# A change to a kernel

A Trainium2 kernel in raw Bass. Each change is traced through the code before it is run; then its result is given, and at the end why.

## The inputs

From the reference program:

~~~python
D_MODEL = 1024
BATCH = 1
SEQ = 256
DEPTH = 2
DEC_BATCH = 8
DEC_SEQ = 4
PAST_LEN = 2048
PAGE_SIZE = 128
D_MIX = D_MODEL
D_RET = D_MIX // 2
D_CONV = D_MIX - D_RET
N_RET_HEADS = 4
HEAD_DK = D_RET // N_RET_HEADS
HEAD_DV = D_RET // N_RET_HEADS
RET_CHUNK = 128
ROPE_BASE = 10000.0
CONV_WIDTH = 31
N_EXPERTS = 16
N_GROUPS = 4
EXPERTS_PER_GROUP = N_EXPERTS // N_GROUPS
TOP_K = 2
D_FF_EXPERT = D_MODEL
MOE_BLOCK = 128
N_MOD = 6
EPS = 1e-6
D_IN = 4 * D_RET + 2 * D_CONV
kernel_name = "hybrid_retention_conformer_grouped_moe_step"
_drawn_inputs = setup_inputs
def setup_inputs(seed: int = 0) -> dict:
    key = jax.random.key(seed)
    ks = jax.random.split(key, 24)
    L, D, E, F = DEPTH, D_MODEL, N_EXPERTS, D_FF_EXPERT
    def nrm(k, shape, s):
        return jax.random.normal(k, shape, jnp.float32) * s
    return {
        "x_prompt": nrm(ks[0], (BATCH, SEQ, D), 1.0),
        "x_sample": nrm(ks[1], (DEC_BATCH, DEC_SEQ, D), 1.0),
        "state_ret": nrm(ks[2], (L, DEC_BATCH, N_RET_HEADS, HEAD_DK, HEAD_DV), 0.5),
        "state_conv": nrm(ks[3], (L, DEC_BATCH, CONV_WIDTH - 1, D_CONV), 0.5),
        "c_prompt": nrm(ks[4], (BATCH, D), 1.0),
        "c_sample": nrm(ks[5], (DEC_BATCH, D), 1.0),
        "w_mod": nrm(ks[6], (L, D, N_MOD * D), 0.5 * D ** -0.5),
        "b_mod": nrm(ks[7], (L, N_MOD * D), 0.02),
        "g_mix_norm": 1.0 + nrm(ks[8], (L, D), 0.02),
        "w_in": nrm(ks[9], (L, D, D_IN), D ** -0.5),
        "w_conv": nrm(ks[10], (L, CONV_WIDTH, D_CONV), CONV_WIDTH ** -0.5),
        "b_conv": nrm(ks[11], (L, D_CONV), 0.02),
        "g_conv_ln": 1.0 + nrm(ks[12], (L, D_CONV), 0.02),
        "b_conv_ln": nrm(ks[13], (L, D_CONV), 0.02),
        "g_ret_gn": 1.0 + nrm(ks[14], (L, D_RET), 0.02),
        "w_out": nrm(ks[15], (L, D_MIX, D), D_MIX ** -0.5),
        "g_ffn_norm": 1.0 + nrm(ks[16], (L, D), 0.02),
        "w_router": nrm(ks[17], (D, E), D ** -0.5),
        "b_router": nrm(ks[18], (E,), 0.01),
        "w_exp_gate": nrm(ks[19], (L, E, D, F), D ** -0.5),
        "w_exp_up": nrm(ks[20], (L, E, D, F), D ** -0.5),
        "w_exp_down": nrm(ks[21], (L, E, F, D), F ** -0.5),
        "g_final": 1.0 + nrm(ks[22], (D,), 0.02),
    }
def setup_inputs(seed=0):
    import zlib
    import numpy as np
    out = dict(_drawn_inputs(seed))
    spreads = {}
    factors = {'g_conv_ln': 3.086,
     'b_conv_ln': 3.09,
     'g_ret_gn': 4.585,
     'g_final': 7.989,
     'b_router': 2.68}
    for name, (base, spread) in spreads.items():
        noise = np.random.default_rng([zlib.crc32(name.encode()), seed]).standard_normal(out[name].shape)
        drawn = base * np.exp(spread * noise) if base else spread * noise
        out[name] = __import__('jax').numpy.asarray(drawn.astype(out[name].dtype))
    for name, factor in factors.items():
        out[name] = (out[name] * factor).astype(out[name].dtype)
    return out
~~~

## The kernel

This version passes the check below. Parts that the changes do not touch are left out, as marked.

~~~python
import math
from contextlib import ExitStack
import numpy as np
import concourse.bass as bass
from concourse import mybir
L, D, SEQ, B, T_DEC = 2, 1024, 256, 8, 4
NS = B * T_DEC
T = SEQ + NS
P = 128
KC = D // P
TILES = [(0, P), (P, P), (2 * P, NS)]
H, DH = 4, 128
D_RET, D_CONV = 512, 512
CT = D_CONV // P
TAPS, HIST = 31, 30
PAST = 2048
E, GROUPS, EPG = 16, 4, 4
# ... lines 18 to 20 left out
NC = 1 + B
# ... lines 22 to 24 left out
UK = 2
UQ = KC // UK
FRING = HIST + SEQ
SRING = HIST + T_DEC
R_GMIX, R_GFFN, R_BMOD, R_BCONV, R_GCLN, R_BCLN, R_GRET, R_GFIN, NROWS = 0, 8, 16, 64, 68, 72, 76, 80, 88
M_SH1, M_SC1, M_GT1, M_SH2, M_SC2, M_GT2 = 0, 8, 16, 24, 32, 40
NMB = NMOD * KC
LG = [math.log(1.0 - 2.0 ** (-5.0 - h)) for h in range(H)]
CDEC_P = [math.exp(P * g) for g in LG]
CDEC_S = [math.exp(T_DEC * g) for g in LG]
CONST = [("ident", 128), ("tri", 128), ("ones", 128), ("fold", 2 * NC), ("decay", 4 * 128), ("sdecay", 4 * NS),
         ("cos", T), ("sin", T), ("qdec", 4 * (P + NS)), ("kdec", 12), ("smask", B), ("iota", 2 * BLK),
         ("ekey", E), ("gkey", GROUPS), ("valid", 3)]
COFF, _o = {}, 0
for _n, _w in CONST:
# ... lines 40 to 45 stand in the diff
    c["ident"] = np.eye(P)
    c["tri"] = (i[:, None] < i[None, :]).astype(float)
    c["ones"] = np.ones((P, P))
    fold = np.zeros((P, 2, NC))
    for r in range(P):
        if r % 32 < NC:
# ... lines 52 to 55 left out
    c["decay"] = np.stack([np.where(rel >= 0, np.exp(np.maximum(rel, 0) * g), 0.0) * scale for g in LG], 1).reshape(P, -1)
    s = np.arange(NS)
    srel = s[None, :] - s[:, None]
    same = (s[None, :] // T_DEC == s[:, None] // T_DEC) & (srel >= 0)
# ... lines 60 to 65 left out
    pos = np.concatenate([np.arange(SEQ), PAST + s % T_DEC]).astype(np.float32)
# ... lines 67 to 69 left out
    qi = np.concatenate([np.arange(P) + 1, s % T_DEC + 1])
    c["qdec"] = np.broadcast_to(np.stack([np.exp(qi * g) for g in LG]).reshape(1, -1), (P, 4 * (P + NS)))
    kd = np.zeros((P, 3, 4))
    for h, g in enumerate(LG):
        kd[:, 0, h] = kd[:, 1, h] = np.exp((P - 1 - i) * g) * scale
        kd[:NS, 2, h] = np.exp((T_DEC - 1 - s % T_DEC) * g) * scale
    c["kdec"] = kd.reshape(P, -1)
    sm = np.zeros((P, B))
    sm[s, s // T_DEC] = 1.0
# ... lines 79 to 86 left out
class Chain:
    def __init__(self, eng, sem):
        self.eng, self.sem, self.n = eng, sem, 0
    def link(self, ins):
        ins.then_inc(self.sem, 1)
        self.n += 1
        self.eng.wait_ge(self.sem, self.n)
def hybrid_step_kernel(nc, x_prompt, x_sample, state_ret, state_conv, c_prompt, c_sample, w_mod, b_mod, g_mix_norm,
# ... lines 95 to 100 left out
    with ctx:
# ... lines 102 to 104 left out
        xT = sb("xT", [P, KC, T])
        hT = sb("hT", [P, KC, T])
        big = sb("big", [P, KC, T])
        cst = sb("cst", [P, NCONST])
        vecT = sb("vecT", [P, L, NROWS])
        wcT = sb("wcT", [P, L, TAPS * CT])
        mod = sb("mod", [P, NMB, NC])
        wr = sb("wr", [P, KC, E])
        brow = sb("brow", [P, E])
        condT = sb("condT", [P, KC, 32])
        stat = sb("stat", [P, 2, T])
# ... lines 116 to 121 left out
        qm = sb("qm", [P, H, B * NS])
# ... lines 123 to 125 left out
        ps = ctx.enter_context(nc.psum_tensor("ps", [P, 8, 512], f32))
# ... lines 127 to 143 left out
        x_tok = cut("setup", 3, D)
        c_tok = cut("setup", D)
        c_sig = cut("setup", D)
        vrows = cut("setup", L, P)
        wcrows = cut("setup", L, P)
# ... lines 149 to 152 left out
        cT = cut("mix", CT, T)
# ... lines 154 to 161 left out
        vmask = cut("mix", D)
# ... lines 163 to 165 left out
        cbt = arena[:, used["mix"] - D - H * P - 1024:used["mix"] - D - H * P] \
            .rearrange("p (a b) -> p a b", a=2)
        cbt_start = used["mix"] - D - H * P - 1024
# ... lines 169 to 173 left out
        vc = proj[:, 8:12, 0:SEQ].rearrange("p h (c e) -> p h c e", c=2)
        head_mean, smp_mean = rt[:, 15, 0:3 * H].rearrange("p (a h) -> p a h", a=3), rt[:, 15, 3 * H:3 * H + 1]
        S_a = big[:, :, :].rearrange("p a b -> p (a b)")[:, 0:2 * B * DH]
# ... lines 177 to 182 left out
        h2tok = cut("moe", 3, D)
# ... lines 184 to 193 left out
        selw = cut("moe", 3, 2 * BLK)
        selw1 = cut("moe", 3, 2 * BLK)
        selT = cut("moe", T)
        assert used["moe"] <= cbt_start
# ... lines 198 to 213 stand in the diff
        tick = sem("tick")
        mix_over, layer_done = sem("mix_over"), sem("layer_done")
        mix_names = """h_scaled h2_scaled var_ready rstd_ready sh_ready hs_ready h_ready cb_trans cb_copied pad_ready
        inproj_done z_sig a_ready proj_copied conv_ready sconv_ready a_trans atok_copied atok_stored hist_stored rot_ready
# ... lines 218 to 227 left out
        S = {n: sem(n) for n in mix_names + moe_names}
# ... lines 229 to 233 left out
        V = type("Signals", (), S)
# ... lines 235 to 237 left out
        SETUP = [0 if s >= G_CONV * UQ else 1 for s in range(NSLOT)]
        PRE = [3 if s >= UQ else 2 for s in range(NSLOT)]
# ... lines 240 to 244 left out
        def _(sp):
            mod_v = w_mod.rearrange("l (q k p) c -> l q p k c", q=UQ, p=P)
            in_v = w_in.rearrange("l (q k p) c -> l q p k c", q=UQ, p=P)
            out_v = w_out.rearrange("l (q k p) c -> l q p k c", q=UQ, p=P)
            exp_v = [w.rearrange("l e (q k p) c -> (l e) q p k c", q=UQ, p=P) for w in (w_exp_gate, w_exp_up, w_exp_down)]
            for row, n, src in ((R_GMIX, 8, g_mix_norm), (R_GFFN, 8, g_ffn_norm), (R_BMOD, NMB, b_mod), (R_BCONV, 4, b_conv),
                                (R_GCLN, 4, g_conv_ln), (R_BCLN, 4, b_conv_ln), (R_GRET, 4, g_ret_gn)):
# ... lines 252 to 258 stand in the diff
                    sp.wait_ge(freed[s], 1)
                    sp.sem_inc(tick, 1)
                    sp.dma_start(ring[:, s], mod_v[0, q, :, :, (1 - j) * D:(2 - j) * D]).then_inc(loaded[s], 16)
            blk = sp.alloc_register("blocks_before")
            sp.reg_mov(blk, 0)
            def conv_load(layer, uses):
                for q in range(UQ):
                    s = G_CONV * UQ + q
                    sp.wait_ge(freed[s], uses(s))
                    sp.sem_inc(tick, 1)
                    sp.dma_start(ring[:, s], in_v[layer, q, :, :, 2 * D:3 * D]).then_inc(loaded[s], 16)
            conv_load(0, lambda s: 1)
            for l in range(L):
                b0 = sp.snap(blk)
                for j in (G_QK, G_VG):
                    for q in range(UQ):
                        s = j * UQ + q
                        sp.wait_ge(freed[s], unit_uses(s, l, 0, b0))
                        sp.sem_inc(tick, 1)
                        sp.dma_start(ring[:, s], in_v[l, q, :, :, j * D:(j + 1) * D]).then_inc(loaded[s], 16)
                def mod_load(group, k, layer, part):
                    for q in range(UQ):
                        s = group * UQ + q
                        sp.wait_ge(freed[s], unit_uses(s, l, k, b0))
                        sp.sem_inc(tick, 1)
                        sp.dma_start(ring[:, s], mod_v[layer, q, :, :, part * D:(part + 1) * D]).then_inc(loaded[s], 16)
# ... lines 285 to 287 left out
                for q in range(UQ):
                    s = 2 * UQ + q
                    sp.wait_ge(freed[s], unit_uses(s, l, 2, b0))
                    sp.sem_inc(tick, 1)
                    sp.dma_start(ring[:, s], out_v[l, q]).then_inc(loaded[s], 16)
                mod_load(1, 2, l, 5)
                with sp.Fori(0, E) as e:
                    b = sp.snap(blk)
                    for j in range(3):
                        for q in range(UQ):
                            s = j * UQ + q
                            sp.wait_ge(freed[s], unit_uses(s, l, PRE[s], b))
                            sp.sem_inc(tick, 1)
                            sp.dma_start(ring[:, s], exp_v[j][bass.ds(l * E + e, 1), q]
                                         .rearrange("a p k c -> (a p) k c")).then_inc(loaded[s], 16)
# ... lines 303 to 305 left out
                if l < L - 1:
                    b1 = sp.snap(blk)
                    for j in range(2):
                        for q in range(UQ):
                            s = j * UQ + q
                            sp.wait_ge(freed[s], unit_uses(s, l, PRE[s], b1))
                            sp.sem_inc(tick, 1)
                            sp.dma_start(ring[:, s], mod_v[l + 1, q, :, :, (1 - j) * D:(2 - j) * D]).then_inc(loaded[s], 16)
# ... lines 314 to 316 left out
            sp.dma_start(yp[:, :, 0:512], x_tok[:, 0:2, 0:512]).then_inc(y_out, 16)
            sp.wait_ge(fin_cd, 1)
            sp.dma_start(yp[:, 0, 512:D], x_tok[:, 0, 512:D]).then_inc(y_out, 16)
            sp.wait_ge(fin_cp, 4)
            sp.dma_start(yp[:, 1, 512:D], x_tok[:, 1, 512:D]).then_inc(y_out, 16)
            sp.wait_ge(fin_cd, 2)
            sp.dma_start(y_sample.rearrange("b t d -> (b t) d"), x_tok[0:NS, 2, :]).then_inc(y_out, 16)
            sp.wait_ge(y_out, 64)
        @block.tensor
        def _(pe):
            def mm(out, lhsT, rhs, start, stop):
                return nc.tensor.matmul(out, lhsT, rhs, start=start, stop=stop, skip_group_check=True)
            def tr(out, in_, n):
                return nc.tensor.transpose(out, in_, ident[0:n, 0:n])
            nn = pe.alloc_register("block_count")
# ... lines 332 to 364 stand in the diff
                    pe.wait_ge(loaded[s], loads(s))
                    for kk in range(UK):
                        for nh in range(2):
                            t = 32 * (kk * 2 + nh)
                            last = mm(ps[t:t + 32, bank, :], condT[:, q * UK + kk, :], ring[:, s, kk, nh * 512:nh * 512 + 512],
                                      q == 0, q == UQ - 1)
                    last.then_inc(freed[s], 1)
            def mod_folds(bank, c0, src):
                for m in range(4):
                    last = mm(ps[:, bank, c0 + m * 2 * NC:c0 + (m + 1) * 2 * NC], src[:, m * P:(m + 1) * P], C("fold"), True, True)
                return last
            def mod_turn(bank, src):
                for m in range(4):
                    last = tr(ps[:, bank, m * P:(m + 1) * P], src[:, m * P:(m + 1) * P], P)
                return last
# ... lines 380 to 388 stand in the diff
                pe.wait_ge(cb_loaded, l * 16 + 16)
                for ct in range(CT):
                    for r in range(2):
                        last = tr(ps[:, 4 + ct // 2, (ct % 2) * 240 + r * 120:(ct % 2) * 240 + r * 120 + 120],
                                  cbt[0:120, r, ct * P:(ct + 1) * P], 120)
                    last.then_inc(V.cb_trans, 1)
                n = 0
# ... lines 396 to 404 stand in the diff
                                pe.wait_ge(V.proj_copied, n - 4 - 8 + 1)
                            elif n % 2 == 0:
                                pe.wait_ge(V.a_ready, (n - 4) // 2 + 1)
                            else:
                                pe.wait_ge(V.z_sig, (n - 4) // 2 + 1)
                        for k in range(KC):
                            if n == 0:
# ... lines 412 to 417 stand in the diff
                                last.then_inc(freed[g * UQ + k // UK], 1)
                            if n in (8, 16) and k == 0:
                                last.then_inc(freed[(G_CONV if n == 8 else G_QK) * UQ + UQ - 1], 1)
                        last.then_inc(V.inproj_done, 1)
                        n += 1
                        if n == 20:
# ... lines 424 to 426 left out
                            feature_sum(6, cT, CT).then_inc(V.ln_sum, 1)
                        if n == 22:
                            pe.wait_ge(V.proj_copied, 12)
                            for t, bank in enumerate((7, 4, 5)):
                                t0, m = TILES[t]
                                for h in range(H):
                                    last = tr(ps[0:m, bank, h * P:(h + 1) * P], proj[:, 8 + h, t0:t0 + m], P)
                                last.then_inc(V.v_trans, 1)
                    if g == G_QK:
                        pe.wait_ge(V.a_ready, 4)
                        pe.wait_ge(V.cb_copied, 4)
                        for ct in range(CT):
                            tr(ps[0:HIST, 4, ct * P:(ct + 1) * P], fullv[:, ct, FRING - HIST:FRING], P)
                        for ct in range(CT):
                            last = tr(ps[0:NS, 5, ct * P:(ct + 1) * P], rtmp[:, ct, :], P)
# ... lines 442 to 445 left out
                for c in range(2):
                    for h in range(H):
                        last = mm(ps[:, 4 + c, h * P:(h + 1) * P], proj[:, 4 + h, c * P:(c + 1) * P], proj[:, h, c * P:(c + 1) * P],
                                  True, True)
                        if c == 0 and h == 0:
                            last.then_inc(freed[G_VG * UQ + UQ - 1], 1)
                    last.then_inc(V.score_done, 1)
                for h in range(H):
                    last = mm(ps[0:NS, 0, h * NS:(h + 1) * NS], proj[:, 4 + h, SEQ:T], proj[:, h, SEQ:T], True, True)
                last.then_inc(V.score_done, 1)
                pe.wait_ge(V.ln_centered, 1)
                mod_slab(6, 2, layer_load(1))
                pe.drain().then_inc(V.mod2_done, 1)
                pe.wait_ge(V.v_copied, 3)
                for t, bank in enumerate((2, 7, 0)):
                    if t == 2:
                        pe.wait_ge(V.sc_ready, 3)
                    t0, m = TILES[t]
# ... lines 464 to 472 left out
                feature_sum(1, lnsq, CT).then_inc(V.ln_var, 1)
# ... lines 474 to 531 left out
                for s in range(2 * UQ, 3 * UQ):
                    pe.wait_ge(loaded[s], layer_load(2)(s))
# ... lines 534 to 563 left out
                feature_sum(7, sq2, KC, arrived=V.norm2_sq).then_inc(V.norm2_sum, 1)
# ... lines 565 to 627 left out
                with pe.Fori(0, E) as e:
                    nsub = pe.value_load(nsubi[0:1, bass.ds(e, 1)], min_val=1, max_val=MAXSUB)
                    with pe.Fori(0, nsub):
                        pe.reg_add(nn, nn, 1)
                        def unit(s):
                            pe.wait_ge(loaded[s], l * (16 * LOADS[s]) + e * 16 + 16 * (SETUP[s] + PRE[s] + 1))
# ... lines 634 to 674 left out
                        for k in range(KC):
# ... lines 676 to 679 left out
                            if k % UK == UK - 1 and k < KC - 1:
# ... lines 681 to 687 left out
                if l < L - 1:
                    mod_slab(2, 0, layer_load(PRE[0] + E))
                    pe.drain().then_inc(mod_done, 1)
                pe.wait_ge(V.x_end, 4)
                combine(3).then_inc(V.last_comb, 1)
                if l < L - 1:
                    pe.wait_ge(mod_evac, 2 * l + 3)
                    mod_turn(2, gs).then_inc(fold_done, 1)
                for i, c in enumerate(CHUNKS):
                    pe.wait_ge(V.next_sq, i + 1)
                    last = mm(ps[:, 6, 0:T], ones, big[:, c, :], i == 0, i == KC - 1)
                last.then_inc(x_summed, 1)
                if l < L - 1:
                    mod_slab(3, 1, layer_load(PRE[UQ] + E))
                    pe.drain().then_inc(mod_done, 1)
                    pe.wait_ge(mod_evac, 2 * l + 4)
                    mod_turn(3, hs).then_inc(fold_done, 1)
                pe.sem_inc(layer_done, 1)
            pe.wait_ge(mix_open, L + 1)
            n = 0
            for hf in range(2):
                for k in range(4):
                    pe.wait_ge(fin_y, 4 * hf + k + 1)
                for t, (t0, m) in enumerate(TILES):
                    for k in range(4):
                        last = tr(ps[0:m, n, k * P:(k + 1) * P], hT[:, hf * 4 + k, t0:t0 + m], P)
# ... lines 714 to 716 left out
        def _(act):
            def a(out, in_, f=ACT.Copy, **kw):
                return nc.scalar.activation(out, in_, f, **kw)
            def shifted(sh, scaled, done):
                for k in range(KC):
                    act.wait_ge(scaled, k + 1)
                    a(hT[:, k, 0:SEQ], hT[:, k, 0:SEQ], ACT.Identity, bias=mod[:, sh + k, 0:1]).then_inc(done, 1)
            def root(buf):
# ... lines 725 to 745 stand in the diff
            for l in range(L):
                act.wait_ge(mix_open, l + 1)
                vec = vecT[:, l, :]
                act.wait_ge(V.var_ready, 1)
                root(stat[:, 1, :])
# ... lines 751 to 753 left out
                for ct in range(CT):
# ... lines 755 to 758 left out
                for i in range(4):
# ... lines 760 to 762 left out
                    a(zsig[:, i % 2, :], ps[:, (2 * i + 1) % 4, 0:T], ACT.Sigmoid).then_inc(V.z_sig, 1)
                for n in range(16):
                    act.wait_ge(V.inproj_done, 8 + n + 1)
                    a(proj[:, n, :], ps[:, n % 4, 0:T]).then_inc(V.proj_copied, 1)
                    if n == 13:
                        for t, bank in enumerate((7, 4, 5)):
                            m = TILES[t][1]
# ... lines 770 to 780 left out
                a(lnsq, cT, ACT.Square).then_inc(V.ln_sq, 1)
                act.wait_ge(V.proj_copied, 16)
                a(gsig, proj[:, 12:16, :], ACT.Sigmoid).then_inc(V.g_sig, 1)
                act.wait_ge(V.st_done, 1)
                act.wait_ge(V.cb_trans, CT)
                a(s1, ps[:, 3, :]).then_inc(V.s1_copied, 1)
                def square_head(h):
                    act.wait_ge(V.o_done, h + 1)
                    a(gn_sq[:, h, :], ps[:, HEAD_BANK[h], 0:T], ACT.Square).then_inc(V.gn_sq, 1)
# ... lines 790 to 812 left out
                for k in range(KC):
                    act.wait_ge(V.x_mid, k + 1)
                    a(sq2[:, k, :], xT[:, k, :], ACT.Square).then_inc(V.norm2_sq, 1)
# ... lines 816 to 837 left out
                with act.Fori(0, nb) as n:
                    act.wait_ge(V.gate_done, n + 1)
                    act.sem_inc(freed[UQ - 1], 1)
                    a(gs, ps[:, 2, :], ACT.Sigmoid).then_inc(V.sig_done, 1)
# ... lines 842 to 846 left out
                    act.sem_inc(freed[3 * UQ - 1], 1)
                    a(ysb, ps[:, 0, :]).then_inc(V.y_copied, 1)
                act.wait_ge(mix_open, l + 2)
                def evac_next(j):
                    act.wait_ge(mod_done, 2 * l + 3 + j)
                    a((gs, hs)[j], ps[:, 2 + j, :]).then_inc(mod_evac, 1)
                for i, c in enumerate(CHUNKS):
                    act.wait_ge(V.x_end, i + 1)
                    a(big[:, c, :], xT[:, c, :], ACT.Square).then_inc(V.next_sq, 1)
                    if i == 5 and l < L - 1:
                        evac_next(0)
                if l < L - 1:
                    evac_next(1)
                act.sem_inc(layer_done, 1)
            act.wait_ge(mix_open, L + 1)
            act.wait_ge(fin_rs, 2)
            a(stat[:, 1, :], stat[:, 1, :], ACT.Sqrt).then_inc(fin_rs, 1)
            for n, (hf, t) in enumerate(((0, 0), (0, 1), (0, 2), (1, 1))):
                m = TILES[t][1]
                act.wait_ge(fin_tr, 3 * hf + t + 1)
                a(x_tok[0:m, t, hf * 512:hf * 512 + 512], ps[0:m, 3 * hf + t, :]).then_inc(fin_cp, 1)
        @block.vector
        def _(dve):
            v = nc.vector
            def bc(ap2, n):
                return ap2.unsqueeze(1).to_broadcast([ap2.shape[0], n, ap2.shape[1]])
# ... lines 873 to 886 stand in the diff
                v.reciprocal(dst, dst).then_inc(V.var_ready, 1)
            def modulated(ch, bank, sh, sca, nth, scaled):
                smp = hT[:, :, SEQ:T].rearrange("p k (b t) -> p k b t", b=B)
                xs = xT[:, :, SEQ:T].rearrange("p k (b t) -> p k b t", b=B)
                v.tensor_tensor(smp, xs, mod[:, sca:sca + KC, 1:NC].unsqueeze(3).to_broadcast([P, KC, B, T_DEC]), ALU.mult)
                inverse_var(ch, stat[:, 1, :], ps[:, bank, 0:T], D)
                dve.wait_ge(V.rstd_ready, nth)
                ch.link(v.tensor_tensor(hT[:, :, SEQ:T], hT[:, :, SEQ:T], bc(stat[:, 1, SEQ:T], KC), ALU.mult))
                v.tensor_tensor(smp, smp, mod[:, sh:sh + KC, 1:NC].unsqueeze(3).to_broadcast([P, KC, B, T_DEC]), ALU.add)
                for k in range(KC):
                    v.scalar_tensor_tensor(hT[:, k, 0:SEQ], xT[:, k, 0:SEQ], mod[:, sca + k, 0:1], stat[:, 1, 0:SEQ],
                                           ALU.mult, ALU.mult).then_inc(scaled, 1)
            def add_gated(ch, bank_of, gt, arrived, done, blocks):
                for m in blocks:
                    dve.wait_ge(arrived, m + 1)
                    src = ps[:, bank_of(m), :]
                    v.tensor_tensor(rtmp[:, m, :].rearrange("p (b t) -> p b t", b=B), src[:, SEQ:T].rearrange("p (b t) -> p b t", b=B),
                                    bl(mod[:, gt + m, 1:NC], T_DEC), ALU.mult).then_inc(V.dchain, 1)
                    ch.n += 1
                    v.scalar_tensor_tensor(xT[:, m, 0:SEQ], src[:, 0:SEQ], mod[:, gt + m, 0:1], xT[:, m, 0:SEQ],
                                           ALU.mult, ALU.add)
                    dve.wait_ge(V.dchain, ch.n)
                    v.tensor_tensor(xT[:, m, SEQ:T], xT[:, m, SEQ:T], rtmp[:, m, :], ALU.add).then_inc(done, 1)
            for l in range(L):
# ... lines 911 to 913 left out
                vec, wc = vecT[:, l, :], wcT[:, l, :]
                def add_mod_bias(fold, j):
                    o = mod[:, j * KC:(j + 1) * KC, :].rearrange("p (n m) c -> p n m c", n=2)
                    bm = vec[:, R_BMOD + j * KC:R_BMOD + (j + 1) * KC].rearrange("p (n m) -> p n m", n=2)
                    src = fold.rearrange("p (m n c) -> p n m c", m=4, n=2)
                    return v.tensor_tensor(o, src, bm.unsqueeze(3).to_broadcast([P, 2, 4, NC]), ALU.add)
                def turned(bank, kk):
                    return ps[:, bank, :].rearrange("p (m k n c) -> p m k n c", m=4, k=2, n=2)[:, :, kk, :, 0:NC]
                def add_turned(bank, j):
                    o = mod[:, j * KC:(j + 1) * KC, :].rearrange("p (n m) c -> p m n c", n=2)
                    bm = vec[:, R_BMOD + j * KC:R_BMOD + (j + 1) * KC].rearrange("p (n m) -> p m n", n=2)
                    ch.link(v.tensor_tensor(o, turned(bank, 0), bm.unsqueeze(3).to_broadcast([P, 4, 2, NC]), ALU.add))
                    return v.tensor_tensor(o, turned(bank, 1), o, ALU.add)
# ... lines 927 to 940 stand in the diff
                    if k == 2:
                        dve.wait_ge(fold_done, 2 * l + 2)
                        add_turned(3, 0).then_inc(V.sh_ready, 1)
                        dve.wait_ge(V.sh_ready, 1)
                        v.tensor_tensor(smp, smp, mod[:, M_SH1:M_SH1 + KC, 1:NC].unsqueeze(3).to_broadcast([P, KC, B, T_DEC]), ALU.add) \
                            .then_inc(V.hs_ready, 1)
# ... lines 947 to 952 stand in the diff
                    dve.wait_ge(V.inproj_done, 2 * i + 1)
                    v.tensor_tensor(fullv[:, i, HIST:FRING], src[:, 0:SEQ], zsig[:, i % 2, 0:SEQ], ALU.mult)
                    v.tensor_tensor(rtmp[:, i, :], src[:, SEQ:T], zsig[:, i % 2, SEQ:T], ALU.mult)
                    v.tensor_tensor(fullv[:, i, FRING:].rearrange("p (b w) -> p b w", b=B)[:, :, HIST:],
                                    src[:, SEQ:T].rearrange("p (b t) -> p b t", b=B),
                                    zsig[:, i % 2, SEQ:T].rearrange("p (b t) -> p b t", b=B), ALU.mult).then_inc(V.a_ready, 1)
                    dve.wait_ge(V.a_ready, i + 1)
                tap_done = [0] * CT
                def conv_tap(ct, tap):
                    wcol = wc[:, tap * CT + ct:tap * CT + ct + 1]
                    src = fullv[:, ct, tap:tap + SEQ]
                    if tap == 0:
                        ins = v.tensor_scalar(cT[:, ct, 0:SEQ], src, wcol, vec[:, R_BCONV + ct:R_BCONV + ct + 1], ALU.mult, ALU.add)
                    else:
                        dve.wait_ge(V.dchain, tap_done[ct])
                        ins = v.scalar_tensor_tensor(cT[:, ct, 0:SEQ], src, wcol, cT[:, ct, 0:SEQ], ALU.mult, ALU.add)
# ... lines 969 to 981 left out
                rest = [[(ct, tap) for tap in range(start, TAPS)] for ct, start in ((0, 21), (1, 16), (2, 8), (3, 0))]
                for n in range(TAPS):
# ... lines 984 to 1009 left out
                v.tensor_tensor(cT, cT, bc(stat[:, 0, :], CT), ALU.subtract).then_inc(V.ln_centered, 1)
# ... lines 1011 to 1018 left out
                for c in range(2):
                    dve.wait_ge(V.score_done, c + 1)
                    v.tensor_tensor(sc[:, c, :], ps[:, 4 + c, :], C("decay"), ALU.mult).then_inc(V.sc_ready, 1)
# ... lines 1022 to 1059 left out
                v.tensor_tensor(cT, cT, bc(stat[:, 1, :], CT), ALU.mult).then_inc(V.ln_scaled, 1)
# ... lines 1061 to 1071 left out
                for j in range(2):
                    add_mod_bias(ps[:, 6, j * 128:j * 128 + KC * NC], 2 + j).then_inc(V.mod2_added, 1)
# ... lines 1074 to 1102 left out
                dve.wait_ge(in_wr, 32)
# ... lines 1104 to 1197 left out
                with dve.Fori(0, nb) as n:
# ... lines 1199 to 1222 left out
                    dve.sem_inc(freed[2 * UQ - 1], 1)
# ... lines 1224 to 1231 left out
                xs = xT[:, :, SEQ:T].rearrange("p k (b t) -> p k b t", b=B)
                ech.link(v.tensor_tensor(racc, racc, mod[:, M_GT2:M_GT2 + KC, 1:NC].unsqueeze(3).to_broadcast([P, KC, B, T_DEC]), ALU.mult))
                ech.link(v.tensor_tensor(xs, xs, racc, ALU.add))
                for i, c in enumerate(CHUNKS):
                    dve.wait_ge(V.last_comb, i // 2 + 1)
                    src = ps[:, PAIR_BANKS[i // 2][i % 2], :]
                    v.tensor_tensor(rtmp[:, c, :].rearrange("p (b t) -> p b t", b=B), src[:, SEQ:T].rearrange("p (b t) -> p b t", b=B),
                                    bl(mod[:, M_GT2 + c, 1:NC], T_DEC), ALU.mult).then_inc(V.echain, 1)
                    ech.n += 1
                    v.scalar_tensor_tensor(xT[:, c, 0:SEQ], src[:, 0:SEQ], mod[:, M_GT2 + c, 0:1], xT[:, c, 0:SEQ], ALU.mult, ALU.add)
                    dve.wait_ge(V.echain, ech.n)
                    v.tensor_tensor(xT[:, c, SEQ:T], xT[:, c, SEQ:T], rtmp[:, c, :], ALU.add).then_inc(V.x_end, 1)
                dve.sem_inc(layer_done, 1)
            dve.wait_ge(mix_open, L + 1)
            dve.wait_ge(x_summed, L + 1)
            v.tensor_scalar(stat[:, 1, :], ps[:, 6, 0:T], 1.0 / D, EPS, ALU.mult, ALU.add).then_inc(fin_rs, 1)
            dve.wait_ge(fin_rs, 1)
            v.reciprocal(stat[:, 1, :], stat[:, 1, :]).then_inc(fin_rs, 1)
            dve.wait_ge(fin_rs, 3)
            for k in range(KC):
                v.scalar_tensor_tensor(hT[:, k, :], xT[:, k, :], vecT[:, 0, R_GFIN + k:R_GFIN + k + 1], stat[:, 1, :],
                                       ALU.mult, ALU.mult).then_inc(fin_y, 1)
            for t in (0, 2):
                m = TILES[t][1]
                dve.wait_ge(fin_tr, 3 + t + 1)
                v.tensor_copy(x_tok[0:m, t, 512:D], ps[0:m, 3 + t, :]).then_inc(fin_cd, 1)
        @block.gpsimd
# ... lines 1259 to 1264 stand in the diff
            pool.wait_ge(rows_copied, 2)
# ... lines 1266 to 1271 stand in the diff
                rets_v = ret_s.rearrange("l b h d e -> l h d b e")
                def state(h):
                    return S_h[h].rearrange("p (b e) -> p b e", b=B)
                def dstate(v5, h):
# ... lines 1276 to 1278 left out
                pool.wait_ge(V.cb_copied, CT)
                pool.wait_ge(V.a_ready, CT)
                pc = Chain(pool, V.pchain)
                win = fullv[:, :, FRING:].rearrange("p c (b w) -> p c b w", b=B)
                slot = cprod.rearrange("p (k c s) -> p k c s", k=8, c=CT)
                flat = cprod.rearrange("p (k w) -> p k w", k=8)
                csum = cpsum.rearrange("p (c s) -> p c s", c=CT)
                for rnd in range(4):
                    for k in range(8):
                        tap = rnd * 8 + k
                        if tap < TAPS:
                            last = gp.tensor_tensor(slot[:, k].rearrange("p c (b t) -> p c b t", b=B), win[:, :, :, tap:tap + T_DEC],
                                                    wc[:, tap * CT:(tap + 1) * CT].unsqueeze(2).unsqueeze(3)
                                                    .to_broadcast([P, CT, B, T_DEC]), ALU.mult)
                        else:
                            last = gp.tensor_copy(slot[:, k], vec[:, R_BCONV:R_BCONV + CT].unsqueeze(2).to_broadcast([P, CT, NS]))
# ... lines 1295 to 1302 left out
                gp.tensor_tensor(cT[:, :, SEQ:T], csum, slot[:, 0], ALU.add).then_inc(V.sconv_ready, 1)
                pool.wait_ge(V.atok_copied, 2)
                pool.dma_start(conv_p[l, 0], atok[0:HIST, 0, :]).then_inc(V.atok_stored, 16)
                for b in range(B):
                    pool.dma_start(conv_s[l, b, HIST - T_DEC:HIST, :],
                                   atok[b * T_DEC:(b + 1) * T_DEC, 1, :]).then_inc(V.hist_stored, 16)
# ... lines 1309 to 1319 left out
                for i, h in enumerate(STATE_ORDER):
                    if i >= 2:
                        pool.wait_ge(V.snew_done, i - 1)
                    gp.tensor_tensor(vmasks[i % 2][0:NS, :].rearrange("p (b e) -> p b e", b=B),
                                     vt[0:NS, 2, h * P:(h + 1) * P].unsqueeze(1).to_broadcast([NS, B, DH]),
                                     C("smask")[0:NS].unsqueeze(2).to_broadcast([NS, B, DH]), ALU.mult).then_inc(V.vmask_ready, 1)
# ... lines 1326 to 1360 left out
~~~

## The check

Each version is built for the chip and then run in the instruction-level simulator with its race detector on. The run must end, and the outputs must be finite and agree with the reference within bounds. A version can fail by a data race, a semaphore race, a deadlock, NaN or inf, wrong values, a read of memory that it has not written, or a refusal by the build. The simulator fills memory that was never written with NaN and refuses most reads of bytes that still belong to an earlier tile.

## Change 1, to the kernel above

~~~diff
--- before.py
+++ after.py
@@ -40,6 +40,7 @@
     COFF[_n] = (_o, _w)
     _o += _w
 NCONST = _o
+NFIRST = COFF["decay"][0]
 def constants():
     c = {}
     i = np.arange(P)
@@ -198,16 +199,18 @@
         HEAD_BANK, VAR_BANK, OUT_BANK = (4, 5, 2, 0), (7, 3, 1, 3), (7, 6, 4, 5)
         STATE_BANKS = ((0, 1), (2, 3))
         STATE_ORDER = (2, 3, 0, 1)
+        X_BANK = (4, 5, 7, 3)
         PAIR_BANKS = ((6, 7), (0, 5), (1, 4), (0, 5))
         CHUNKS = [c for j in range(4) for c in (j, 4 + j)]
         def sem(name):
             return ctx.enter_context(nc.semaphore(name))
         loaded = [sem(f"unit_loaded{s}") for s in range(NSLOT)]
         freed = [sem(f"unit_freed{s}") for s in range(NSLOT)]
-        in_const, in_x, in_c, in_rows, in_wr = (sem(n) for n in ("in_const", "in_x", "in_c", "in_rows", "in_wr"))
-        (cpad, c_sigd, c_act, c_trans, cond_ready, x_trans, x_copied, rows_trans, rows_copied, mod_done, mod_evac,
+        in_first, in_const, in_x, in_c, in_rows, in_taps, in_wr = (sem(n) for n in (
+            "in_first", "in_const", "in_x", "in_c", "in_rows", "in_taps", "in_wr"))
+        (cpad, cond_step, x_trans, x_copied, x_squared, rows_trans, rows_copied, mod_done, mod_evac,
          fold_done) = (sem(n) for n in (
-             "cpad", "c_sigd", "c_act", "c_trans", "cond_ready", "x_trans", "x_copied", "rows_trans", "rows_copied",
+             "cpad", "cond_step", "x_trans", "x_copied", "x_squared", "rows_trans", "rows_copied",
              "mod_done", "mod_evac", "fold_done"))
         mix_open, moe_open, y_out, fin_cp = (sem(n) for n in ("mix_open", "moe_open", "y_out", "fin_cp"))
         cb_loaded, routed, x_summed = sem("cb_loaded"), sem("routed"), sem("x_summed")
@@ -252,7 +255,6 @@
                 sp.dma_start(vrows[row:row + n, :, :], src.rearrange("l (r p) -> r l p", p=P)).then_inc(in_rows, 16)
             for l in range(L):
                 sp.dma_start(vrows[R_GFIN:R_GFIN + 8, l, :], g_final.rearrange("(r p) -> r p", p=P)).then_inc(in_rows, 16)
-            sp.dma_start(wcrows[0:TAPS * CT, :, :], w_conv.rearrange("l t (c p) -> (t c) l p", p=P)).then_inc(in_rows, 16)
             for j in range(2):
                 for q in range(UQ):
                     s = j * UQ + q
@@ -332,33 +334,31 @@
             taken = pe.alloc_register("chunks_taken")
             for s in range(NSLOT):
                 pe.sem_inc(freed[s], 1)
-            pe.wait_ge(in_const, 16)
-            pe.wait_ge(c_act, 1)
-            for k in range(KC):
-                last = tr(ps[:, 2, k * 16:k * 16 + NC], c_tok[0:NC, k * P:(k + 1) * P], NC)
-            last.then_inc(c_trans, 1)
-            pe.wait_ge(in_rows, 16 * 10)
-            for l in range(L):
-                tr(ps[:, 0, l * P:l * P + NROWS], vrows[0:NROWS, l, :], NROWS)
-                last = tr(ps[:, 1, l * P:l * P + TAPS * CT], wcrows[0:TAPS * CT, l, :], TAPS * CT)
-            last.then_inc(rows_trans, 1)
-            pe.wait_ge(in_x, 48)
-            for k in range(KC):
-                if k >= 2:
-                    pe.wait_ge(x_copied, k - 1)
-                for t0, n in TILES:
-                    last = tr(ps[:, 6 + k % 2, t0:t0 + n], x_tok[0:n, t0 // P, k * P:(k + 1) * P], n)
-                last.then_inc(x_trans, 1)
             def feature_sum(bank, src, n, width=T, arrived=None):
                 for k in range(n):
                     if arrived:
                         pe.wait_ge(arrived, k + 1)
                     last = mm(ps[:, bank, 0:width], ones, src[:, k, :], k == 0, k == n - 1)
                 return last
-            pe.wait_ge(x_copied, KC + 1)
-            feature_sum(6, big, KC).then_inc(x_summed, 1)
-            pe.wait_ge(cond_ready, 1)
-            pe.wait_ge(rows_copied, 2)
+            pe.wait_ge(in_first, 16)
+            pe.wait_ge(cond_step, 2)
+            for k in range(KC):
+                last = tr(ps[:, 2, k * 16:k * 16 + NC], c_tok[0:NC, k * P:(k + 1) * P], NC)
+            last.then_inc(cond_step, 1)
+            pe.wait_ge(in_x, 48)
+            for k in range(KC):
+                if k >= 4:
+                    pe.wait_ge(x_copied, k - 3)
+                for t0, n in TILES:
+                    last = tr(ps[:, X_BANK[k % 4], t0:t0 + n], x_tok[0:n, t0 // P, k * P:(k + 1) * P], n)
+                last.then_inc(x_trans, 1)
+            pe.wait_ge(in_rows, 16 * 9)
+            for l in range(L):
+                last = tr(ps[:, 0, l * P:l * P + NROWS], vrows[0:NROWS, l, :], NROWS)
+            last.then_inc(rows_trans, 1)
+            feature_sum(6, big, KC, arrived=x_squared).then_inc(x_summed, 1)
+            pe.wait_ge(cond_step, 4)
+            pe.wait_ge(rows_copied, 1)
             def mod_slab(bank, j, loads):
                 for q in range(UQ):
                     s = j * UQ + q
@@ -380,9 +380,14 @@
             for j in range(2):
                 mod_slab(j, j, lambda s: 16)
                 pe.drain().then_inc(mod_done, 1)
+                if j == 0:
+                    pe.wait_ge(in_taps, 16)
+                    pe.wait_ge(x_copied, KC)
+                    for l in range(L):
+                        last = tr(ps[:, 7, l * P:l * P + TAPS * CT], wcrows[0:TAPS * CT, l, :], TAPS * CT)
+                    last.then_inc(rows_trans, 1)
                 pe.wait_ge(mod_evac, j + 1)
                 mod_turn(2 + j, modS[:, j, :]).then_inc(fold_done, 1)
-            pe.wait_ge(x_copied, KC)
             pe.wait_ge(in_wr, 32)
             for l in range(L):
                 pe.wait_ge(mix_open, l + 1)
@@ -396,9 +401,6 @@
                 def layer_load(k):
                     return lambda s: l * (16 * LOADS[s]) + 16 * (SETUP[s] + k + 1)
                 for g, cols in ((G_CONV, [0, 4, 1, 5, 2, 6, 3, 7]), (G_QK, range(8)), (G_VG, range(8))):
-                    for q in range(UQ):
-                        s = g * UQ + q
-                        pe.wait_ge(loaded[s], layer_load(0)(s))
                     for m in cols:
                         if n >= 4:
                             if n - 4 >= 8:
@@ -412,6 +414,9 @@
                                 if k == 0:
                                     pe.wait_ge(V.hs_ready, 1)
                                 pe.wait_ge(V.h_ready, k + 1)
+                            if m == cols[0] and k % UK == 0:
+                                s = g * UQ + k // UK
+                                pe.wait_ge(loaded[s], layer_load(0)(s))
                             last = mm(ps[:, n % 4, 0:T], ring[:, g * UQ + k // UK, k % UK, m * P:(m + 1) * P], hT[:, k, :],
                                       k == 0, k == KC - 1)
                             if m == cols[-1] and k % UK == UK - 1 and k < KC - 1:
@@ -725,21 +730,18 @@
                 a(buf, buf, ACT.Sqrt).then_inc(V.rstd_ready, 1)
             act.dma_start(c_tok[0:1, :], c_prompt).then_inc(in_c, 16)
             act.dma_start(c_tok[1:NC, :], c_sample).then_inc(in_c, 16)
-            act.dma_start(cst[:, :], consts).then_inc(in_const, 16)
+            act.dma_start(cst[:, 0:NFIRST], consts[:, 0:NFIRST]).then_inc(in_first, 16)
             act.dma_start(x_tok[:, 0:2, :], x_prompt[0].rearrange("(r p) d -> p r d", p=P)).then_inc(in_x, 16)
             act.dma_start(x_tok[0:NS, 2, :], x_sample.rearrange("b t d -> (b t) d")).then_inc(in_x, 32)
-            act.dma_start(wr[:, :, :], w_router.rearrange("(k p) e -> p k e", p=P)).then_inc(in_wr, 16)
-            act.dma_start(brow[:, :], b_router.partition_broadcast(P)).then_inc(in_wr, 16)
+            act.dma_start(cst[:, NFIRST:], consts[:, NFIRST:]).then_inc(in_const, 16)
             act.wait_ge(in_c, 32)
-            a(c_sig[0:NC, :], c_tok[0:NC, :], ACT.Sigmoid).then_inc(c_sigd, 1)
-            act.wait_ge(c_trans, 1)
+            a(c_sig[0:NC, :], c_tok[0:NC, :], ACT.Sigmoid).then_inc(cond_step, 1)
+            act.wait_ge(cond_step, 3)
             act.wait_ge(cpad, 1)
-            a(condT[:, :, 0:NC], ps[:, 2, 0:KC * 16].rearrange("p (k c) -> p k c", k=KC)[:, :, 0:NC]).then_inc(cond_ready, 1)
+            a(condT[:, :, 0:NC], ps[:, 2, 0:KC * 16].rearrange("p (k c) -> p k c", k=KC)[:, :, 0:NC]).then_inc(cond_step, 1)
             for k in range(0, KC):
-                act.wait_ge(x_trans, k + 1)
-                a(xT[:, k, :], ps[:, 6 + k % 2, 0:T]).then_inc(x_copied, 1)
-            act.wait_ge(x_copied, KC)
-            a(big[:, :, :], xT[:, :, :], ACT.Square).then_inc(x_copied, 1)
+                act.wait_ge(x_copied, k + 1)
+                a(big[:, k, :], xT[:, k, :], ACT.Square).then_inc(x_squared, 1)
             for j in range(2):
                 act.wait_ge(mod_done, j + 1)
                 a(modS[:, j, :], ps[:, j, :]).then_inc(mod_evac, 1)
@@ -873,14 +875,15 @@
             def bl(ap2, n):
                 return ap2.unsqueeze(2).to_broadcast([ap2.shape[0], ap2.shape[1], n])
             v.memset(condT[:, :, :], 0.0).then_inc(cpad, 1)
-            v.memset(qm[:, :, :], 0.0)
-            dve.wait_ge(c_sigd, 1)
-            v.tensor_tensor(c_tok[0:NC, :], c_tok[0:NC, :], c_sig[0:NC, :], ALU.mult).then_inc(c_act, 1)
+            dve.wait_ge(cond_step, 1)
+            v.tensor_tensor(c_tok[0:NC, :], c_tok[0:NC, :], c_sig[0:NC, :], ALU.mult).then_inc(cond_step, 1)
+            for k in range(KC):
+                dve.wait_ge(x_trans, k + 1)
+                v.tensor_copy(xT[:, k, :], ps[:, X_BANK[k % 4], 0:T]).then_inc(x_copied, 1)
             dve.wait_ge(rows_trans, 1)
             v.tensor_copy(vecT[:, :, :], ps[:, 0, 0:L * P].rearrange("p (l r) -> p l r", l=L)[:, :, 0:NROWS]).then_inc(rows_copied, 1)
-            v.tensor_copy(wcT[:, :, :], ps[:, 1, 0:L * P].rearrange("p (l r) -> p l r", l=L)[:, :, 0:TAPS * CT]).then_inc(rows_copied, 1)
-            dve.wait_ge(rows_copied, 2)
-            dve.wait_ge(in_const, 16)
+            v.memset(qm[:, :, :], 0.0)
+            dve.wait_ge(rows_copied, 1)
             dve.wait_ge(x_copied, KC)
             def inverse_var(ch, dst, src, n):
                 ch.link(v.tensor_scalar(dst, src, 1.0 / n, EPS, ALU.mult, ALU.add))
@@ -927,14 +930,18 @@
                 def scale_to_gain(sca, gain):
                     return v.scalar_tensor_tensor(mod[:, sca:sca + KC, :], mod[:, sca:sca + KC, :], 1.0,
                                                   bl(vec[:, gain:gain + KC], NC), ALU.add, ALU.mult)
+                if l == 0:
+                    dve.wait_ge(x_summed, 1)
+                    inverse_var(ch, stat[:, 1, :], ps[:, 6, 0:T], D)
                 dve.wait_ge(fold_done, 2 * l + 1)
                 ch.link(add_turned(2, 1))
                 ch.link(scale_to_gain(M_SC1, R_GMIX))
                 smp = hT[:, :, SEQ:T].rearrange("p k (b t) -> p k b t", b=B)
                 v.tensor_tensor(smp, xT[:, :, SEQ:T].rearrange("p k (b t) -> p k b t", b=B),
                                 mod[:, M_SC1:M_SC1 + KC, 1:NC].unsqueeze(3).to_broadcast([P, KC, B, T_DEC]), ALU.mult)
-                dve.wait_ge(x_summed, l + 1)
-                inverse_var(ch, stat[:, 1, :], ps[:, 6, 0:T], D)
+                if l > 0:
+                    dve.wait_ge(x_summed, l + 1)
+                    inverse_var(ch, stat[:, 1, :], ps[:, 6, 0:T], D)
                 dve.wait_ge(V.rstd_ready, 1)
                 ch.link(v.tensor_tensor(hT[:, :, SEQ:T], hT[:, :, SEQ:T], bc(stat[:, 1, SEQ:T], KC), ALU.mult))
                 for k in range(KC):
@@ -947,6 +954,11 @@
                     v.scalar_tensor_tensor(hT[:, k, 0:SEQ], xT[:, k, 0:SEQ], mod[:, M_SC1 + k, 0:1], stat[:, 1, 0:SEQ],
                                            ALU.mult, ALU.mult).then_inc(V.h_scaled, 1)
                 v.memset(fullv[:, :, 0:HIST], 0.0).then_inc(V.pad_ready, 1)
+                if l == 0:
+                    dve.wait_ge(in_const, 16)
+                    dve.wait_ge(rows_trans, 2)
+                    v.tensor_copy(wcT[:, :, :], ps[:, 7, 0:L * P].rearrange("p (l r) -> p l r", l=L)[:, :, 0:TAPS * CT]).then_inc(rows_copied, 1)
+                    dve.wait_ge(rows_copied, 2)
                 def gate_in(i):
                     dve.wait_ge(V.z_sig, i + 1)
                     src = ps[:, (2 * i) % 4, :]
@@ -1259,6 +1271,9 @@
         def _(pool):
             gp = nc.gpsimd
             hist_v = state_conv.rearrange("l b t c -> l (b t) c").rearrange("l (r p) c -> l p r c", p=120)
+            pool.dma_start(wcrows[0:TAPS * CT, :, :], w_conv.rearrange("l t (c p) -> (t c) l p", p=P)).then_inc(in_taps, 16)
+            pool.dma_start(wr[:, :, :], w_router.rearrange("(k p) e -> p k e", p=P)).then_inc(in_wr, 16)
+            pool.dma_start(brow[:, :], b_router.partition_broadcast(P)).then_inc(in_wr, 16)
             pool.dma_start(cbt[0:120, :, :], hist_v[0]).then_inc(cb_loaded, 16)
             pool.sem_inc(mix_open, 1)
             pool.sem_inc(moe_open, 1)
@@ -1266,6 +1281,7 @@
             for l in range(L):
                 vec, wc = vecT[:, l, :], wcT[:, l, :]
                 pool.wait_ge(x_summed, l + 1)
+                pool.wait_ge(V.hs_ready, 1)
                 pool.dma_start(conv_s[l, :, 0:HIST - T_DEC, :].rearrange("b t c -> b (t c)"),
                                state_conv[l, :, T_DEC:HIST, :].rearrange("b t c -> b (t c)")).then_inc(V.hist_stored, 16)
                 ret_v = state_ret.rearrange("l b h d e -> l h d b e")
~~~

### Trace

1. Hunks in order.
- `NFIRST = COFF["decay"][0]`: a column split of `cst`.
- Declarations: `X_BANK = (4, 5, 7, 3)`; semaphores `in_first`, `in_taps`, `cond_step` and `x_squared` arrive; `c_sigd`, `c_act`, `c_trans` and `cond_ready` go.
- SP: the `wcrows` load leaves.
- PE setup: new order; x through banks 4, 5, 7, 3; rows in bank 0; feature sum in bank 6 by chunk.
- PE mod loop: taps transposed into bank 7; the later `x_copied` wait goes.
- PE in-projection: `loaded` waits move into the k loop.
- ACT setup: `cst` in two DMAs; the router loads leave; ACT squares by chunk and no longer copies x.
- DVE setup: copies x; the `qm` memset moves; `wcT` copy removed here.
- DVE layer: variance earlier for l = 0; `wcT` copied from bank 7 after the pad memset.
- Pool: loads `wcrows`, `wr`, `brow`; an extra `hs_ready` wait.

2. Constants. Offsets: ident 0, tri 128, ones 256, fold 384 with width 2*9 = 18, so `NFIRST` = 402. COFF entries are `(_o, _w)`, so `[0]` is the offset. PE's early reads are ident and ones, and fold also lies below 402; PE waits `in_first` 16. Could anyone read columns 402 and up too early? DVE waits `in_const` 16 before its second `rows_copied` increment and before `gate_in(0)`. Pool's loop starts behind `rows_copied` 2. PE passes n = 4 only with `a_ready` 1, which follows the DVE wait, so ACT work behind later projections is ordered too. DVE never waits `in_first`, but its `x_summed` wait follows PE's wait on it. Closed.

3. `cond_step`. ACT sigmoid makes 1; DVE waits 1 and its multiply makes 2; PE waits 2 and its last transpose makes 3; ACT waits 3 and `cpad`, and its copy makes 4; PE waits 4 before `mod_slab`. Each increment depends on the one before, so no value has two possible sources. The PE queue meets `cond_step` 2 before any x work, and nothing on ACT or DVE up to there needs x. No cycle.

4. x transposes. k = 0..3 write banks 4, 5, 7, 3. At k = 4 PE waits `x_copied` 1 and rewrites bank 4, whose reader is DVE copy 0. At k = 7 it waits 4, which covers bank 3 of k = 3. `in_x` reaches 16 + 32 = 48. DVE copies wait `x_trans` k+1 and read the same `X_BANK`. Bank 2 is being read by ACT for `condT`; x never uses it. VectorE may read PSUM and write SBUF.

5. Squares and sum. ACT waits `x_copied` k+1, writes `big[:, k]`, increments `x_squared`; PE's `feature_sum` waits k+1 and accumulates in bank 6, start only at k = 0. Can the queues lock? DVE after its eight copies waits `rows_trans` 1; PE does the rows before the sum, and the rows need only DMA. ACT needs `cond_step` 3, already issued by PE. No cycle. DVE waits `x_copied` 8 before it rereads xT.

6. Rows. SP issues 7 + 2 = 9 loads on `in_rows`, matching 16*9. PE transposes to bank 0, DVE copies `vecT` and increments `rows_copied` to 1; PE waits 1 before `mod_slab(0, ...)` overwrites bank 0. Bank 1 now has no setup content before `mod_slab(1, ...)`. DVE waits `rows_copied` 1 before vec reads.

7. Taps. Pool loads partitions 0..123 of `wcrows`; PE waits `in_taps` 16. Bank 7 last held x chunk 6; PE waits `x_copied` 8. Two transposes land at columns 0..123 and 128..251; by the Trainium skill's PSUM page, clearing written bits leaves data alone and nothing accumulates here, so the second does not damage the first. `rows_trans` goes to 2 and DVE copies bank 7. The next visible bank 7 writer is the n = 22 v transpose, reached only after `a_ready` waits; `gate_in` follows the `wcT` copy on DVE. Bank order closed.

8. Does the later read of `wcrows` meet an arena writer? DVE's `fullv` pad memset comes after its k == 2 wait on `fold_done` 2, and PE's taps transposes come before even `fold_done` 1. ACT's history copies need `cb_trans`, issued later on PE. `cbt` was already loaded unordered against the old `wcrows` DMA, and neither extent changed. ACT's `modS` write, released by `mod_done` 1, can now overlap the taps read; the placement of `modS` is in left-out lines, so no fault is shown there.

9. Mod phase. Bank 2 is rewritten by `mod_turn(2)` after `cond_step` 4. Bank 3 is rewritten by `mod_turn(3)`; its x reader is closed by the `x_copied` 8 wait inside j == 0, which replaces the removed later wait. History transposes in banks 4 and 5 also come behind it. PE after `mod_done` 1 waits `in_taps`, whose DMA is first on Pool's queue with no wait before it.

10. DVE layer 0. It waits `x_summed` 1, links the variance and increments `var_ready`; then `fold_done` 1. ACT reaches `root` only after both evacuations, needing `mod_done` 2. PE reaches that after `mod_turn(2)`, which needs no DVE result past `rows_copied` 1. DVE's `rstd_ready` wait is thus met, then `fold_done` 2. Chain objects count issued links, so the reordering keeps wait values matched. `stat[:, 1]` is not touched between variance and use. For l = 1 the old order stays.

11. `wcT`. Readers are `conv_tap` on DVE and Pool's products. DVE waits `rows_copied` 2 after its copy; Pool waits 2 before its loop. Does Pool now wait for something it must itself supply? Its `sem_inc(mix_open, 1)` and the `wcrows` and `cbt` loads come before that wait, and otherwise the DVE path to the second increment needs PE, ACT and `in_const`. No cycle.

12. Pool's `hs_ready` wait. DVE increments it once per layer at k == 2, after `fold_done` 2l+2; no visible Pool result of that layer feeds it beyond `mix_open`. PE already waits the same value. The clear of the mix semaphores is in left-out lines; the new wait sits after `x_summed` l+1 in Pool's own order. `hist_stored` totals are unchanged.

13. PE `loaded` waits. For group G_CONV at n = 0: k = 0, 2, 4, 6 wait slots g*4+0..3 just before the first matmul of each, and k = 1, 3, 5, 7 use the same slot. Later columns reuse loaded slots. At n = 8, k = 0 the wait on the QK slot precedes `freed` for the last conv slot. Could that QK load need that free? The old code waited all four QK slots before it, so the new wait is weaker. Closed.

14. `qm` memset. It now follows the `vecT` copy. Later DVE links complete behind it on the strict FIFO, and other engines use `qm` only in the mix phase behind such signals. `wr` and `brow` arrive with `in_wr` 32, waited by PE and DVE; plain loads from GpSimd are legal.

15. Weighing. No cycle, uncovered bank or unwritten read follows from the printed lines. The riskiest new access is the taps transpose into bank 7 with its late `wcrows` read; `pe.wait_ge(x_copied, KC)` with `pe.wait_ge(in_taps, 16)` closes its front, and `a_ready` behind the `wcT` copy closes its back. The unseen residue is the address of `modS` and the clear of the mix semaphores. The forecast is a pass.

Verdict before the run: it passes the check (chance of passing: 85 in 100).

### Result

The version failed with a data race.

~~~text
RaceCondition: Single-core race (core 0)
READ(hT) without proper synchronization with prior op WRITE(hT) which is DVE instruction #18, but this READ is only synchronized with DVE instructions through #17.
Prior Instruction I-2963 : DVE TensorTensor wait:S[dchain]>=4 out=[dt.float32@hT_set+256:[[2304, 128], [288, 8], [1, 32]]] in=[dt.float32@xT_set+256:[[2304, 128], [288, 8], [1, 32]], dt.float32@mod_set+73:[[432, 128], [9, 8], [1, 8], [0, 4]]] op=AluOpType.mult 
Current Instruction I-2965 : DVE TensorTensor wait:S[rstd_ready]>=1 out=[dt.float32@hT_set+256:[[2304, 128], [288, 8], [1, 32]]] in=[dt.float32@hT_set+256:[[2304, 128], [288, 8], [1, 32]], dt.float32@stat_set+544:[[576, 128], [0, 8], [1, 32]]] op=AluOpType.mult  update:S[dchain]++1
~~~

## Trying a fix

The message sets I-2963, the DVE multiply that writes `smp` (`hT` columns 256 to 287) behind `dchain` 4, against I-2965, which reads those columns after `rstd_ready` 1. I-2963 is DVE instruction #18; the reader is synchronized only through #17. In layer 0 the links are 1 for the variance, 2 and 3 for `add_turned(2, 1)`, 4 for `scale_to_gain`. The `smp` multiply has no increment. Before the change, `inverse_var` followed it, so its link and then `var_ready` covered the write. The added `if l == 0:` block moves that call ahead of the multiply, so `rstd_ready` descends from older DVE work. Layer 1 and `modulated` keep the covering order. A repair must supply a completed wait or an explicit drain between multiply and read; linking the multiply itself does so and leaves the early variance.

~~~diff
--- before.py
+++ after.py
@@ -938,6 +938,6 @@
                 ch.link(scale_to_gain(M_SC1, R_GMIX))
                 smp = hT[:, :, SEQ:T].rearrange("p k (b t) -> p k b t", b=B)
-                v.tensor_tensor(smp, xT[:, :, SEQ:T].rearrange("p k (b t) -> p k b t", b=B),
-                                mod[:, M_SC1:M_SC1 + KC, 1:NC].unsqueeze(3).to_broadcast([P, KC, B, T_DEC]), ALU.mult)
+                ch.link(v.tensor_tensor(smp, xT[:, :, SEQ:T].rearrange("p k (b t) -> p k b t", b=B),
+                                        mod[:, M_SC1:M_SC1 + KC, 1:NC].unsqueeze(3).to_broadcast([P, KC, B, T_DEC]), ALU.mult))
                 if l > 0:
                     dve.wait_ge(x_summed, l + 1)
~~~

The multiply now raises `dchain` to 5 in layer 0 and DVE waits for it before the in-place product reads `hT`. The printed later waits take their values from `ch.n`, so the extra link shifts them together; a fixed `dchain` count could only stand in left-out lines. The wait needs nothing but DVE's own queue, so no cycle arises. A second fault, likeliest around `wcrows`, `modS` or the semaphore clear, remains the main risk. Chance of passing: 83 in 100.

The patched version passed the check.

The run confirms that the missing wait was the fault and that the check finds no second one; the patched version was not run on a chip. The patch cures the fault and keeps the early variance. In layer 1, where `inverse_var` already covers the write, the link is extra order. "The printed later waits take their values from `ch.n`" rests in part on left-out lines: `conv_tap` waits on `tap_done[ct]`, which is filled there.

## Why change 1 failed

The deciding rule comes from the message and agrees with the Trainium skill's VectorE page: the DRAIN does not make a same-engine read-after-write safe.

Chip harm is unclear (not run). No printed line orders the pair, yet `rstd_ready` needs `mod_done` 2 and both evacuations on ACT, while the multiply waits for nothing on another engine past `fold_done` 1, so the wait is likely to last past the write.

The trace in hindsight. Step 10 missed the fault. Its sentence "Chain objects count issued links, so the reordering keeps wait values matched" holds, but matched counts do not cover a write that has no link; beyond that the step checked only deadlock and whether `stat[:, 1]` was touched. It assumed that every producer between the links was covered. The diff showed `v.tensor_tensor(smp, ...)` without `ch.link` or `then_inc`, and below it `inverse_var` now under `if l > 0:`. Following the `rstd_ready` wait back through `root` to `var_ready` would have led to a reciprocal issued before the multiply.

Step 15 ranked the bank 7 taps transpose as the riskiest access and never named this pair. Its summary rules out a cycle, an uncovered bank and an unwritten read, but it does not consider an unordered SBUF read, so its forecast of a pass is false.

To carry over. When a linked block moves from between an unsignalled Vector write and its Vector reader, check in every loop trip what still signals that write's completion, and see whether at least one remaining wait before the read goes back to an increment on the write itself or on a later Vector compute instruction, or whether an explicit drain stands between the two.
